# A change to a kernel

A Trainium2 kernel in Tile. Each change is traced through the code before it is run; then its result is given, and at the end why.

## The inputs

From the reference program:

~~~python
D_MODEL = 2048
BATCH = 1
SEQ = 512
DEPTH = 1
DEC_BATCH = 1
DEC_SEQ = 32
PAST_LEN = 128
CHUNK = 64
Q_BLOCK = 128
HGRN_HEADS = 8
HGRN_DK = 128
HGRN_DV = 128
D_HGRN = HGRN_HEADS * HGRN_DK
MLA_HEADS = 8
Q_LORA = 512
KV_LORA = 256
QK_NOPE = 128
QK_ROPE = 64
V_HEAD = 128
D_MLA = MLA_HEADS * V_HEAD
D_MIX = D_HGRN + D_MLA
D_IN = 4 * D_HGRN + Q_LORA + KV_LORA + QK_ROPE
SPLITS = [D_HGRN, 2 * D_HGRN, 3 * D_HGRN, 4 * D_HGRN, 4 * D_HGRN + Q_LORA, 4 * D_HGRN + Q_LORA + KV_LORA]
D_FF = 5632
CONV_W = 3
ROPE_THETA = 10000.0
LN_EPS = 1e-5
RMS_EPS = 1e-6
ALPHA = (2.0 * DEPTH) ** 0.25
BETA = (8.0 * DEPTH) ** -0.25
kernel_name = "hymba_hgrn2_mla_convffn_stream_step"
_drawn_inputs = setup_inputs
def setup_inputs(seed: int = 0) -> dict:
    key = jax.random.key(seed)
    ks = jax.random.split(key, 32)
    def nrm(k, shape, scale):
        return jax.random.normal(k, shape, dtype=jnp.float32) * scale
    return {
        "x_prompt": nrm(ks[0], (BATCH, SEQ, D_MODEL), 1.0),
        "x_sample": nrm(ks[1], (DEC_BATCH, DEC_SEQ, D_MODEL), 1.0),
        "cache_kv_latent": nrm(ks[2], (DEPTH, DEC_BATCH, PAST_LEN, KV_LORA), 1.0),
        "cache_k_rope": nrm(ks[3], (DEPTH, DEC_BATCH, PAST_LEN, QK_ROPE), 1.0),
        "state_hgrn": nrm(ks[4], (DEPTH, DEC_BATCH, HGRN_HEADS, HGRN_DK, HGRN_DV), 0.5),
        "cache_ffn_conv": nrm(ks[5], (DEPTH, DEC_BATCH, CONV_W - 1, D_FF), 1.0),
        "lb_param": nrm(ks[6], (DEPTH + 1, D_HGRN), 1.0),
        "ln_in_g": 1.0 + nrm(ks[7], (D_MODEL,), 0.02),
        "ln_in_b": nrm(ks[8], (D_MODEL,), 0.02),
        "w_in": nrm(ks[9], (DEPTH, D_MODEL, D_IN), D_MODEL ** -0.5),
        "hgrn_norm_g": 1.0 + nrm(ks[10], (DEPTH, D_HGRN), 0.02),
        "q_a_g": 1.0 + nrm(ks[11], (DEPTH, Q_LORA), 0.02),
        "w_q_b": nrm(ks[12], (DEPTH, Q_LORA, MLA_HEADS * (QK_NOPE + QK_ROPE)), Q_LORA ** -0.5),
        "kv_a_g": 1.0 + nrm(ks[13], (DEPTH, KV_LORA), 0.02),
        "w_kv_b": nrm(ks[14], (DEPTH, KV_LORA, MLA_HEADS * (QK_NOPE + V_HEAD)), KV_LORA ** -0.5),
        "w_out": nrm(ks[15], (DEPTH, D_MIX, D_MODEL), BETA * D_MIX ** -0.5),
        "ln1_g": 1.0 + nrm(ks[16], (DEPTH, D_MODEL), 0.02),
        "ln1_b": nrm(ks[17], (DEPTH, D_MODEL), 0.02),
        "w_ffn_up": nrm(ks[18], (DEPTH, D_MODEL, D_FF), D_MODEL ** -0.5),
        "w_ffn_gate": nrm(ks[19], (DEPTH, D_MODEL, D_FF), D_MODEL ** -0.5),
        "conv_w": nrm(ks[20], (DEPTH, CONV_W, D_FF), CONV_W ** -0.5),
        "conv_b": nrm(ks[21], (DEPTH, D_FF), 0.02),
        "w_ffn_down": nrm(ks[22], (DEPTH, D_FF, D_MODEL), BETA * D_FF ** -0.5),
        "ln2_g": 1.0 + nrm(ks[23], (DEPTH, D_MODEL), 0.02),
        "ln2_b": nrm(ks[24], (DEPTH, D_MODEL), 0.02),
    }
def setup_inputs(seed=0):
    import zlib
    import numpy as np
    out = dict(_drawn_inputs(seed))
    spreads = {}
    factors = {'cache_k_rope': 2.694,
     'hgrn_norm_g': 8.0,
     'q_a_g': 8.0,
     'kv_a_g': 2.69,
     'ln1_g': 2.781,
     'ln1_b': 2.706,
     'conv_b': 8.0,
     'ln2_g': 2.87,
     'ln2_b': 2.837}
    for name, (base, spread) in spreads.items():
        noise = np.random.default_rng([zlib.crc32(name.encode()), seed]).standard_normal(out[name].shape)
        drawn = base * np.exp(spread * noise) if base else spread * noise
        out[name] = __import__('jax').numpy.asarray(drawn.astype(out[name].dtype))
    for name, factor in factors.items():
        out[name] = (out[name] * factor).astype(out[name].dtype)
    return out
~~~

## The kernel

This version passes the check below. Parts that the changes do not touch are left out, as marked.

~~~python
from contextlib import ExitStack
import concourse.bass as bass
import concourse.tile as tile
from concourse import bass_utils, mybir
from concourse._compat import with_exitstack
F32 = mybir.dt.float32
R = mybir.dt.float32r
I32 = mybir.dt.int32
AF = mybir.ActivationFunctionType
ALU = mybir.AluOpType
AX = mybir.AxisListType
PSUM = bass.MemoryType.PSUM
P = 128
D = 2048
KD = D // P
TP = 512
TS = 32
T = TP + TS
HT = T // 2
PAST = 128
NK = TP + PAST + TS
HEADS = 8
D_IN = 4928
F_FF = 5632
NF = F_FF // P
ALPHA = 2.0 ** 0.25
LN_EPS = 1e-5
RMS_EPS = 1e-6
SCALE = 192 ** -0.5
C_LNIN_G, C_LNIN_B, C_LN1_G, C_LN1_B, C_LN2_G, C_LN2_B = (16 * i for i in range(6))
C_HG = 96
C_QAG = 104
C_KVG = 108
C_LBA = 110
C_LBB = 118
C_CW0, C_CW1, C_CW2, C_CB = (126 + NF * i for i in range(4))
C_HIST = 126 + 4 * NF
N_PAR = C_HIST + 4 * NF
TOK = [(0, 128), (128, 256), (256, 384), (384, 512), (416, 544)]
LEVELS = [1, 2, 4, 8, 16, 32, 64]
@with_exitstack
def tile_encoder_step(ctx, tc, xp, xs, w_in, w_q_b, w_kv_b, w_out, w_up, w_gate, w_down,
                      par_d, latp_d, krp_d, st_d, ident_d, cos_d, sin_d, amask_d, hmask_d,
                      y_d, lat_d, kr_d, stp_d, sts_d, conv_d):
    nc = tc.nc
    V, A, G, PE = nc.vector, nc.scalar, nc.gpsimd, nc.tensor
    const = ctx.enter_context(tc.tile_pool(name="const", bufs=1))
    wp = ctx.enter_context(tc.tile_pool(name="wp", bufs=3))
    ap = ctx.enter_context(tc.tile_pool(name="ap", bufs=KD))
    dram = ctx.enter_context(tc.tile_pool(name="dram", bufs=1, space=bass.MemoryType.DRAM))
    h0_dr = [dram.tile([P, T], F32, name=f"h0d{k}", tag=f"h0d{k}") for k in range(KD)]
    cat_dr = [dram.tile([P, 2, T], F32, name=f"catd{k}", tag=f"catd{k}") for k in range(KD // 2)]
    par = const.tile([P, N_PAR], F32, name="par")
    ident = const.tile([P, P], F32, name="ident")
    ones = const.tile([P, 1], F32, name="ones")
    nhalf = const.tile([P, 5], F32, name="nhalf")
    lb = const.tile([P, 8], F32, name="lb")
    oml = const.tile([P, 8], F32, name="oml")
    def col(c):
        return par[:, c:c + 1]
    def halves(x):
        return x.rearrange("p (j c) -> p j c", j=2)
    def load_raw(src, kc, ncols):
        raw = wp.tile([P, 1024], F32, name="raw", tag="raw")
        rv = raw[:, :kc * ncols].rearrange("p (k c) -> p k c", k=kc)
        nc.sync.dma_start(rv, src)
        return rv
    def split_w(rv, kc, ncols, views=None):
        wh = wp.tile([P, 1024], R, name="wh", tag="wh")
        wl = wp.tile([P, 1024], R, name="wl", tag="wl")
        hv = wh[:, :kc * ncols].rearrange("p (k c) -> p k c", k=kc)
        lv = wl[:, :kc * ncols].rearrange("p (k c) -> p k c", k=kc)
        for src, dst in (views or [(lambda t: t, lambda t: t)]):
            A.activation(dst(hv), src(rv), AF.Copy)
            V.tensor_tensor(out=dst(lv), in0=src(rv), in1=dst(hv).bitcast(F32), op=ALU.subtract)
        return hv, lv
    def piece(src, kc, ncols):
        return split_w(load_raw(src, kc, ncols), kc, ncols)
    def mm3(ps, w, wcols, a, hs, first, last):
        wh, wl = w
        ah, al = a
        prods = ((wh, ah), (wh, al), (wl, ah))
        for i, (ww, aa) in enumerate(prods):
            for j in hs:
                PE.matmul(ps[:, j, :HT], ww[:, wcols[0]:wcols[1]], aa[:, j * HT:(j + 1) * HT],
                          start=first and i == 0, stop=last and i == 2, skip_group_check=True)
    def gemm(tiles, pieces, act, nk, kc=4, korder=None):
        ks = korder or list(range(nk))
        for kk in range(nk // kc):
            wh, wl = pieces(ks[kk * kc] // kc)
            for t, ps in enumerate(tiles):
                for k in range(kc):
                    kg = ks[kk * kc + k]
                    mm3(ps, (wh[:, kg % kc], wl[:, kg % kc]), (t * P, t * P + P), act(kg), (0, 1),
                        kk == 0 and k == 0, kk == nk // kc - 1 and k == kc - 1)
    def split_act(src, bufs=None, pool=None, th="aH", tl="aL", h_eng=None, n=T):
        pool = pool or ap
        h = pool.tile([P, n], R, name=th, tag=th, **({"bufs": bufs} if bufs else {}))
        l = pool.tile([P, n], R, name=tl, tag=tl, **({"bufs": bufs} if bufs else {}))
        if h_eng == "v":
            V.tensor_copy(h, src)
        else:
            A.activation(h, src, AF.Copy)
        V.tensor_tensor(out=l, in0=src, in1=h.bitcast(F32), op=ALU.subtract)
        return h, l
    def tok_sums(ps, src):
        for j, (a, b) in enumerate(TOK):
            PE.matmul(ps[:, j:j + 1], src[:, a:b], ones, start=True, stop=True)
    def tok_bcast(ps, r):
        for j in range(4):
            PE.matmul(ps[:, j * P:(j + 1) * P], r[:, j:j + 1].to_broadcast([P, P]), ident, start=True, stop=True)
        PE.matmul(ps[:, 512:544], r[:, 4:5].to_broadcast([P, P]), ident[:, 96:128], start=True, stop=True)
    def rsqrt_cols(dst, src, n, scale, eps, tmp):
        V.tensor_scalar(out=tmp, in0=src, scalar1=scale, scalar2=eps, op0=ALU.mult, op1=ALU.add)
        G.tensor_tensor(out=dst, in0=tmp, in1=nhalf[:, :n], op=ALU.pow)
    ph1 = ExitStack()
    psm = ph1.enter_context(tc.tile_pool(name="psm", bufs=2, space=PSUM))
    aH, aL = [], []
    with tc.tile_pool(name="p0", bufs=1) as p0, tc.tile_pool(name="ps0", bufs=2, space=PSUM) as ps0:
        xt = []
        for j in range(5):
            n = P if j < 4 else TS
            x_t = p0.tile([P, D], F32, name=f"x{j}", tag=f"x{j}")
            src = xp[j * P:(j + 1) * P, :] if j < 4 else xs
            for q in range(2):
                nc.sync.dma_start(x_t[:n, q * 1024:(q + 1) * 1024], src[:, q * 1024:(q + 1) * 1024])
            xt.append(x_t)
        G.dma_start(ident, ident_d)
        G.dma_start(par, par_d)
        V.memset(ones, 1.0)
        V.memset(nhalf, -0.5)
        for j in range(5):
            n = P if j < 4 else TS
            x_t = xt[j]
            st = p0.tile([P, 4, 6], F32, name="st", tag="st", bufs=2)
            mv = p0.tile([P, 2], F32, name="mv", tag="mv", bufs=2)
            rs = p0.tile([P, 2], F32, name="rs", tag="rs", bufs=2)
            for q in range(4):
                V.bn_stats(out=st[:n, q], in_=x_t[:n, q * 512:(q + 1) * 512])
            V.bn_aggr(out=mv[:n], in_=st[:n])
            G.tensor_scalar(out=rs[:n, 0:1], in0=mv[:n, 1:2], scalar1=1.0, scalar2=LN_EPS, op0=ALU.mult, op1=ALU.add)
            G.tensor_tensor(out=rs[:n, 1:2], in0=rs[:n, 0:1], in1=nhalf[:n, 0:1], op=ALU.pow)
            V.tensor_scalar(out=x_t[:n], in0=x_t[:n], scalar1=mv[:n, 0:1], scalar2=rs[:n, 1:2],
                            op0=ALU.subtract, op1=ALU.mult)
        for k in range(KD):
            tp = ps0.tile([P, 1024], F32, name="tp", tag="tp")
            for j in range(5):
                n = P if j < 4 else TS
                PE.transpose(tp[:, j * P:j * P + n], xt[j][:n, k * P:(k + 1) * P], ident[:n, :n])
            h0 = p0.tile([P, T], F32, name="h0", tag="h0", bufs=3)
            A.activation(h0, tp[:, :T], AF.Identity, bias=col(C_LNIN_B + k), scale=col(C_LNIN_G + k))
            h, l = split_act(h0, h_eng="v")
            aH.append(h)
            aL.append(l)
            G.dma_start(h0_dr[k], h0)
        la, lbx, le = (p0.tile([P, 8], F32, name=f"lbt{i}", tag=f"lbt{i}") for i in range(3))
        a_, b_ = par[:, C_LBA:C_LBA + 8], par[:, C_LBB:C_LBB + 8]
        V.tensor_tensor(out=lbx, in0=a_, in1=b_, op=ALU.max)
        V.tensor_tensor(out=la, in0=a_, in1=lbx, op=ALU.subtract)
        V.tensor_tensor(out=le, in0=b_, in1=lbx, op=ALU.subtract)
        A.activation(la, la, AF.Exp)
        A.activation(le, le, AF.Exp)
        V.tensor_tensor(out=lbx, in0=la, in1=le, op=ALU.add)
        V.reciprocal(lbx, lbx)
        V.tensor_tensor(out=lb, in0=la, in1=lbx, op=ALU.mult)
        V.tensor_tensor(out=oml, in0=le, in1=lbx, op=ALU.mult)
    def act(k):
        return aH[k], aL[k]
    pss = ph1.enter_context(tc.tile_pool(name="pss", bufs=1, space=PSUM))
    hp = ph1.enter_context(tc.tile_pool(name="hp", bufs=6))
    def main_tile():
        return psm.tile([P, 2, 512], F32, name="main", tag="main")
    def sw_tile():
        return pss.tile([P, 1024], F32, name="sw", tag="sw")
    def s1_tile():
        return pss.tile([P, 512], F32, name="s1", tag="s1", bufs=2)
    def hold(t):
        return t[:, :, :HT]
    w_in_k = w_in.rearrange("(k p) c -> p k c", p=P)
    def in_pieces(c0, n):
        return lambda kk: piece(w_in_k[:, kk * 4:kk * 4 + 4, c0:c0 + n], 4, n)
    def head_pieces(h, s0):
        return in_pieces(h * 512 + s0 * P, 256)
    hq, hf, hi, hgate = {}, {}, {}, {}
    def head_qf(h):
        tiles = [main_tile(), main_tile()]
        gemm(tiles, head_pieces(h, 0), act, KD)
        q = hp.tile([P, T], F32, name="hproj", tag="hproj")
        A.activation(halves(q), hold(tiles[0]), AF.Copy)
        f = hp.tile([P, T], F32, name="hproj", tag="hproj")
        A.activation(halves(f), hold(tiles[1]), AF.Sigmoid)
        V.tensor_scalar(out=f, in0=f, scalar1=oml[:, h:h + 1], scalar2=lb[:, h:h + 1], op0=ALU.mult, op1=ALU.add)
        hq[h], hf[h] = q, f
    def head_ig(h):
        tiles = [main_tile(), main_tile()]
        gemm(tiles, head_pieces(h, 2), act, KD)
        i = hp.tile([P, T], F32, name="hproj", tag="hproj")
        A.activation(halves(i), hold(tiles[0]), AF.Copy)
        g = hp.tile([P, T], F32, name="hproj", tag="hproj")
        A.activation(halves(g), hold(tiles[1]), AF.Sigmoid)
        V.tensor_tensor(out=halves(g), in0=halves(g), in1=hold(tiles[1]), op=ALU.mult)
        hi[h], hgate[h] = i, g
    with tc.tile_pool(name="mp", bufs=1) as mp:
        cos = mp.tile([P, T], F32, name="cos")
        sin = mp.tile([P, T], F32, name="sin")
        amask = mp.tile([64, 2, 64], F32, name="amask")
        krs = mp.tile([P, NK], F32, name="krs")
# ... lines 208 to 212 left out
        def tt():
            return mp.tile([P, T], F32, name="t", tag="t", bufs=7)
# ... lines 215 to 227 left out
        def rms_fin(sq, n):
            ps = s1_tile()
            tok_sums(ps, sq)
            r0 = mp.tile([P, 5], F32, name="r0", tag="r0", bufs=2)
            r1 = mp.tile([P, 5], F32, name="r1", tag="r1", bufs=2)
            rsqrt_cols(r1, ps[:, :5], 5, 1.0 / n, RMS_EPS, r0)
            rb = sw_tile()
            tok_bcast(rb, r1)
            return rb
        def rope(x, dst_parts):
            sw = tt()
            for b in range(2):
                o = b * 64
                G.dma_start(sw[o:o + 32, :], x[o + 32:o + 64, :])
                G.dma_start(sw[o + 32:o + 64, :], x[o:o + 32, :])
            V.tensor_tensor(out=x, in0=x, in1=cos, op=ALU.mult)
            V.tensor_tensor(out=sw, in0=sw, in1=sin, op=ALU.mult)
            for dst, a, b in dst_parts:
                V.tensor_tensor(out=dst, in0=x[:, a:b], in1=sw[:, a:b], op=ALU.add)
        cq_sq = []
        cqx = []
        tiles = [main_tile(), main_tile()]
        gemm(tiles, in_pieces(4096, 256), act, KD)
        sq, xs_ = rms(tiles, 512, 0, None)
        cqx += xs_
        tiles = [main_tile(), main_tile()]
        gemm(tiles, in_pieces(4096 + 256, 256), act, KD)
        for ps in tiles:
# ... lines 256 to 261 left out
        rb = rms_fin(sq, 512)
# ... lines 263 to 269 left out
        tiles = [main_tile(), main_tile()]
        gemm(tiles, in_pieces(4096 + 512, 256), act, KD)
        sq, xs_ = rms(tiles, 256, 0, None)
        rb = rms_fin(sq, 256)
        latH, latL = [], []
        for k in range(2):
            lx = mp.tile([P, NK], F32, name="lx", tag="lx", bufs=2)
# ... lines 277 to 287 left out
        for kk in range(2):
            rv = load_raw(w_in_k[:, kk * 8:kk * 8 + 8, 4096 + 768:4096 + 832], 8, 64)
            wh = wp.tile([P, 1024], R, name="wh", tag="wh")
            wl = wp.tile([P, 1024], R, name="wl", tag="wl")
# ... lines 292 to 306 left out
        VT = [(0, 128), (128, 256), (256, 384), (384, 512), (512, 640), (544, 672)]
        def proj_pair(pr):
            ws = []
            for kk in range(2):
                rv = load_raw(w_q_k[:, kk * 2:kk * 2 + 2, pr * 384:(pr + 1) * 384], 2, 384)
                r4 = lambda t: t.rearrange("p k (h c) -> p k h c", h=2)
                ws.append(split_w(rv, 2, 384, [
                    (lambda t: r4(t)[:, :, :, 0:128], lambda t: t[:, :, 0:256].rearrange("p k (h c) -> p k h c", h=2)),
                    (lambda t: r4(t)[:, :, :, 128:192], lambda t: t[:, :, 256:384].rearrange("p k (h c) -> p k h c", h=2)),
                ]))
            qs = []
            for t in (2, 0, 1):
                ps = main_tile()
                for k in range(4):
                    wh, wl = ws[k // 2]
                    mm3(ps, (wh[:, k % 2], wl[:, k % 2]), (t * P, t * P + P), (qaH[k], qaL[k]), (0, 1), k == 0, k == 3)
                x = tt()
                A.activation(halves(x), hold(ps), AF.Copy)
                if t == 2:
                    rope(x, [(x, 0, T)])
                qs.append(x)
            qr, qn = qs[0], qs[1:]
            wkh, wkl = piece(w_kv_k[:, :, pr * 512:(pr + 1) * 512], 2, 512)
            kn = []
            for h in range(2):
                ps = main_tile()
                for k in range(2):
                    for i, (w, a) in enumerate(((wkh, latH), (wkh, latL), (wkl, latH))):
                        for j in range(2):
                            PE.matmul(ps[:, j, :336], w[:, k, h * 256:h * 256 + 128], a[k][:, j * 336:(j + 1) * 336],
                                      start=k == 0 and i == 0, stop=k == 1 and i == 2, skip_group_check=True)
                x = mp.tile([P, NK], F32, name="kn", tag="kn", bufs=2)
                A.activation(halves(x), ps[:, :, :336], AF.Copy)
                kn.append(x)
            vt = mp.tile([P, 6, 2, P], F32, name="vt", tag="vt")
            for g in range(3):
                ps = main_tile()
                for j in range(2):
                    a, b = VT[g * 2 + j]
                    for k in range(2):
                        for i, (w, l) in enumerate(((wkh, latH), (wkh, latL), (wkl, latH))):
                            PE.matmul(ps[:, j, :256], l[k][:, a:b],
                                      w[:, k, :].rearrange("p (h c) -> p h c", h=2)[:, :, 128:256],
                                      start=k == 0 and i == 0, stop=k == 1 and i == 2)
                A.activation(vt[:, 2 * g:2 * g + 2].rearrange("p j h c -> p j (h c)"), ps[:, :, :256], AF.Copy)
            return qn, qr, kn, vt
        def softmax(sc, n, nq, keys):
            mx = mp.tile([P, 2], F32, name="mx", tag="mx", bufs=2)
            rs = mp.tile([P, 2], F32, name="rsum", tag="rsum", bufs=2)
            p = mp.tile([P, 2, 512], F32, name="p", tag="p", bufs=2)
# ... lines 357 to 366 left out
        def attend(pr, qn, qr, kn, vt):
            o = mp.tile([P, 2, T], F32, name="o", tag="o")
            for b in range(4):
                nk = (b + 1) * P
                q0 = b * P
                sc = sw_tile().rearrange("p (j c) -> p j c", j=2)
                for j in range(2):
                    PE.matmul(sc[:, j, :nk], qn[j][:, q0:q0 + P], kn[j][:, :nk], start=True, stop=False)
                    PE.matmul(sc[:, j, :nk], qr[j * 64:(j + 1) * 64, q0:q0 + P], krs[j * 64:(j + 1) * 64, :nk],
                              start=False, stop=True)
                V.tensor_tensor(out=sc[:64, :, q0 + 64:nk], in0=sc[:64, :, q0 + 64:nk], in1=amask, op=ALU.add)
                p = softmax(sc[:, :, :nk], 2, P, nk)
                pT = []
                for j in range(2):
                    tp = s1_tile()
                    for k in range(b + 1):
                        PE.transpose(tp[:, k * P:(k + 1) * P], p[:, j, k * P:(k + 1) * P], ident)
                    t = mp.tile([P, 512], F32, name="pT", tag="pT", bufs=2)
                    A.activation(t[:, :nk], tp[:, :nk], AF.Copy)
                    pT.append(t)
                po = s1_tile()
                for j in range(2):
                    for k in range(b + 1):
                        PE.matmul(po[:, j * P:(j + 1) * P], vt[:, k, j, :], pT[j][:, k * P:(k + 1) * P],
                                  start=k == 0, stop=k == b)
                A.activation(o[:, :, q0:q0 + P], po[:, :256].rearrange("p (j c) -> p j c", j=2), AF.Copy)
            sc = sw_tile()
            for j in range(2):
                s = slice(j * 32, j * 32 + 32)
                PE.matmul(sc[s, :160], qn[j][:, TP:T], kn[j][:, TP:NK], start=True, stop=False,
                          tile_position=(0, j * 32), skip_group_check=True)
                PE.matmul(sc[s, :160], qr[j * 64:(j + 1) * 64, TP:T], krs[j * 64:(j + 1) * 64, TP:NK],
                          start=False, stop=True, tile_position=(j * 64, j * 32), skip_group_check=True)
            p = softmax(sc[:64, :160].rearrange("p (j c) -> p j c", j=1), 1, 64, 160)
            tp = s1_tile()
            PE.transpose(tp[:, 0:64], p[:64, 0, 0:128], ident[:64, :64])
            PE.transpose(tp[:, 64:128], p[:64, 0, 32:160], ident[:64, :64])
            t = mp.tile([P, 512], F32, name="pT", tag="pT", bufs=2)
            A.activation(t[:, :P], tp[:, :P], AF.Copy)
            po = s1_tile()
            for j in range(2):
                PE.matmul(po[:, j * 32:(j + 1) * 32], vt[:, 4, j, :], t[:, j * 32:(j + 1) * 32], start=True, stop=False)
                PE.matmul(po[:, j * 32:(j + 1) * 32], vt[96:128, 5, j, :], t[96:128, 64 + j * 32:96 + j * 32],
                          start=False, stop=True, tile_position=(96, 0))
            A.activation(o[:, :, TP:T], po[:, :64].rearrange("p (j c) -> p j c", j=2), AF.Copy)
            G.dma_start(cat_dr[4 + pr], o)
        head_qf(0)
        cur = proj_pair(0)
        filler = [lambda: head_ig(0), None, None]
        for pr in range(4):
            attend(pr, *cur)
            if pr < 3:
                cur = proj_pair(pr + 1)
            if pr == 0:
                head_ig(0)
            elif pr == 1:
                head_qf(1)
    with tc.tile_pool(name="gp", bufs=1) as gp:
        hm = gp.tile([P, T + 272 * 7], I32, name="hm")
        G.dma_start(hm, hmask_d)
        attnT = [gp.tile([P, T], F32, name=f"attnT{i}", tag=f"attnT{i}") for i in range(2)]
        for t in attnT:
            G.memset(t, 0.0)
        def recurrence(h):
            q, f, v, gate = hq[h], hf[h], hi[h], hgate[h]
            at = attnT[h % 2]
            s0 = gp.tile([P, P], F32, name="s0", tag="s0", bufs=2)
            nc.sync.dma_start(s0, st_d[h])
            Kp = gp.tile([P, T], F32, name="Kp", tag="Kp", bufs=2)
            Qp = gp.tile([P, T], F32, name="Qp", tag="Qp", bufs=2)
            G.tensor_scalar(out=Kp, in0=f, scalar1=-1.0, scalar2=1.0, op0=ALU.mult, op1=ALU.add)
            V.tensor_tensor(out=Qp, in0=q, in1=f, op=ALU.mult)
            dps = sw_tile()
            for j, (a, b) in enumerate(TOK):
                t0 = a if j < 4 else TP
                PE.matmul(dps[:, t0:b], Kp[:, a:b], q[:, t0:b], start=True, stop=True)
            V.copy_predicated(out=at, mask=hm[:, :T], data=dps[:, :T])
            tot = f
            for li, m in enumerate(LEVELS):
                n = T if m <= 16 else TP
                nb = n // (2 * m)
                Qv = Qp[:, :n].rearrange("p (b w m) -> p b w m", w=2, m=m)
                Kv = Kp[:, :n].rearrange("p (b w m) -> p b w m", w=2, m=m)
                Av = at[:, :n].rearrange("p (b w m) -> p b w m", w=2, m=m)
                Tv = tot[:, :n // m].rearrange("p (b w) -> p b w", w=2)
                ps = s1_tile()
                bt = 64 // m
                for j, (a, b) in enumerate(TOK[:5 if m <= 16 else 4]):
                    if j < 4:
                        PE.matmul(ps[:, j * 64:(j + 1) * 64], Kp[:, a:b], Qv[:, j * bt:(j + 1) * bt, 1, :],
                                  start=True, stop=True)
                    else:
                        PE.matmul(ps[:, 256:272], Kp[:, a:b], Qv[:, 4 * bt:nb, 1, :], start=True, stop=True)
                V.copy_predicated(out=Av[:, :, 1, :],
                                  mask=hm[:, T + 272 * li:T + 272 * li + n // 2].rearrange("p (b m) -> p b m", m=m),
                                  data=ps[:, :n // 2].rearrange("p (b m) -> p b m", m=m))
                V.tensor_tensor(out=Qv[:, :, 1, :], in0=Qv[:, :, 1, :], in1=Tv[:, :, 0:1].to_broadcast([P, nb, m]),
                                op=ALU.mult)
                G.tensor_tensor(out=Kv[:, :, 0, :], in0=Kv[:, :, 0, :], in1=Tv[:, :, 1:2].to_broadcast([P, nb, m]),
                                op=ALU.mult)
                nt = gp.tile([P, 272], F32, name="tot", tag="tot", bufs=3)
                G.tensor_tensor(out=nt[:, :nb], in0=Tv[:, :, 0], in1=Tv[:, :, 1], op=ALU.mult)
                if m == 16:
                    tots = nt
                tot = nt
            kT = gp.tile([P, 5, P], F32, name="kT", tag="kT", bufs=1)
            vT = gp.tile([P, 5, P], F32, name="vT", tag="vT", bufs=1)
            for src, dst in ((v, vT), (Kp, kT)):
                tp = sw_tile()
                for j, (a, b) in enumerate(TOK):
                    PE.transpose(tp[:, j * P:(j + 1) * P], src[:, a:b], ident)
                A.activation(dst.rearrange("p j c -> p (j c)"), tp[:, :640], AF.Copy)
            ss = s1_tile()
            for c in range(4):
                PE.matmul(ss[:, c * P:(c + 1) * P], kT[:, c], vT[:, c], start=True, stop=True)
            S = [None]
            for c in range(4):
                sc = gp.tile([P, P], F32, name="S", tag="S", bufs=5)
                if c == 0:
                    V.tensor_copy(sc, ss[:, 0:P])
                else:
                    V.scalar_tensor_tensor(out=sc, in0=S[c], scalar=tot[:, c:c + 1], in1=ss[:, c * P:(c + 1) * P],
                                           op0=ALU.mult, op1=ALU.add)
                S.append(sc)
            G.dma_start(stp_d[h], S[4])
            ss = s1_tile()
            PE.matmul(ss[:, :P], kT[96:128, 4], vT[96:128, 4], start=True, stop=True, tile_position=(96, 0))
            s1o = gp.tile([P, P], F32, name="s1o", tag="s1o", bufs=2)
            V.scalar_tensor_tensor(out=s1o, in0=s0, scalar=tots[:, 16:17], in1=ss[:, :P], op0=ALU.mult, op1=ALU.add)
            G.dma_start(sts_d[h], s1o)
            ops_ = sw_tile()
            for c in range(4):
                cs = slice(c * P, (c + 1) * P)
                PE.matmul(ops_[:, cs], vT[:, c], at[:, cs], start=True, stop=c == 0)
                if c:
                    PE.matmul(ops_[:, cs], S[c], Qp[:, cs], start=False, stop=True)
            PE.matmul(ops_[:, TP:T], vT[:, 4], at[:, TP:T], start=True, stop=False)
            PE.matmul(ops_[:, TP:T], s0, Qp[:, TP:T], start=False, stop=True)
            o = gp.tile([P, T], F32, name="og", tag="og", bufs=2)
            sq = gp.tile([P, T], F32, name="sqg", tag="sqg", bufs=1)
            A.activation(o, ops_[:, :T], AF.Copy)
            A.activation(sq, o, AF.Square)
            ps = s1_tile()
            tok_sums(ps, sq)
            r0 = gp.tile([P, 5], F32, name="r0", tag="r0", bufs=2)
            r1 = gp.tile([P, 5], F32, name="r1", tag="r1", bufs=2)
            rsqrt_cols(r1, ps[:, :5], 5, 1.0 / P, RMS_EPS, r0)
            rb = sw_tile()
            tok_bcast(rb, r1)
            V.scalar_tensor_tensor(out=o, in0=o, scalar=col(C_HG + h), in1=rb[:, :T], op0=ALU.mult, op1=ALU.mult)
            V.tensor_tensor(out=o, in0=o, in1=gate, op=ALU.mult)
            G.dma_start(cat_dr[h // 2][:, h % 2, :], o)
        recurrence(0)
        head_ig(1)
        recurrence(1)
        for h in range(2, HEADS):
            head_qf(h)
            head_ig(h)
            recurrence(h)
    ph1.close()
    psA = ctx.enter_context(tc.tile_pool(name="psA", bufs=2, space=PSUM))
    zp = ctx.enter_context(tc.tile_pool(name="zp", bufs=KD))
    seq = [0]
    def acc_tile():
        seq[0] += 1
        return psA.tile([P, 2, 512], F32, name="acc", tag=f"acc{(seq[0] - 1) // 2 % 2}")
    def layer_norm(pool, z, n_first, finish):
        pass
    w_out_k = w_out.rearrange("(k p) c -> p k c", p=P)
    class Norm:
        def __init__(self, pool):
            self.pool, self.s1, self.s2, self.c, self.z = pool, None, None, None, []
        def wide(self, tag, bufs=1):
            return self.pool.tile([P, T], F32, name=tag, tag=tag, bufs=bufs)
        def small(self, tag):
            return self.pool.tile([P, 5], F32, name=tag, tag=tag, bufs=1)
        def sq(self, z):
            d = self.wide("n_d", 2)
            V.tensor_tensor(out=d, in0=z, in1=self.cb, op=ALU.subtract)
            A.activation(d, d, AF.Square)
            if self.s2 is None:
                self.s2 = d
                self.s2 = self.wide("n_s2")
                V.tensor_copy(self.s2, d)
            else:
                V.tensor_tensor(out=self.s2, in0=self.s2, in1=d, op=ALU.add)
        def add(self, z):
            self.z.append(z)
            n = len(self.z)
            if n == 1:
                self.s1 = self.wide("n_s1")
                G.tensor_scalar(out=self.s1, in0=z, scalar1=1.0, scalar2=None, op0=ALU.mult)
            else:
                (V if n == KD else G).tensor_tensor(out=self.s1, in0=self.s1, in1=z, op=ALU.add)
            if n == KD // 2:
                ps = acc_tile().rearrange("p j c -> p (j c)")
                tok_sums(ps, self.s1)
                self.ct = self.small("n_ct")
                V.tensor_scalar(out=self.ct, in0=ps[:, :5], scalar1=2.0 / D, scalar2=None, op0=ALU.mult)
                ps = acc_tile().rearrange("p j c -> p (j c)")
                tok_bcast(ps, self.ct)
                self.cb = self.wide("n_cb")
                V.tensor_copy(self.cb, ps[:, :T])
                for zz in self.z:
                    self.sq(zz)
            elif n > KD // 2:
                self.sq(z)
        def stats(self):
            ps = acc_tile().rearrange("p j c -> p (j c)")
            tok_sums(ps, self.s1)
            tok_sums(ps[:, 5:10], self.s2)
            mu, dm, m2, va, rs = (self.small(f"n_{t}") for t in ("mu", "dm", "m2", "va", "rs"))
            V.tensor_scalar(out=mu, in0=ps[:, :5], scalar1=1.0 / D, scalar2=None, op0=ALU.mult)
            V.tensor_tensor(out=dm, in0=mu, in1=self.ct, op=ALU.subtract)
            V.tensor_tensor(out=m2, in0=dm, in1=dm, op=ALU.mult)
            V.scalar_tensor_tensor(out=va, in0=ps[:, 5:10], scalar=1.0 / D, in1=m2, op0=ALU.mult, op1=ALU.subtract)
            V.tensor_scalar(out=va, in0=va, scalar1=1.0, scalar2=LN_EPS, op0=ALU.mult, op1=ALU.add)
            G.tensor_tensor(out=rs, in0=va, in1=nhalf, op=ALU.pow)
            ps = acc_tile().rearrange("p j c -> p (j c)")
            tok_bcast(ps, mu)
            self.mub = self.wide("n_cb")
            A.activation(self.mub, ps[:, :T], AF.Copy)
            ps = acc_tile().rearrange("p j c -> p (j c)")
            tok_bcast(ps, rs)
            self.rsb = self.wide("n_s1")
            A.activation(self.rsb, ps[:, :T], AF.Copy)
    x1H, x1L, ys = [], [], []
    with tc.tile_pool(name="wo", bufs=1) as wo:
        cH, cL = {}, {}
        for k in list(range(8, 16)) + list(range(8)):
            cx = wo.tile([P, T], F32, name="cx", tag="cx", bufs=4)
            nc.sync.dma_start(cx, cat_dr[k // 2][:, k % 2, :])
            cH[k], cL[k] = split_act(cx)
        nrm = Norm(wo)
        zt = []
        for g in range(8):
            tiles = [acc_tile(), acc_tile()]
            gemm(tiles, lambda kk: piece(w_out_k[:, kk * 4:kk * 4 + 4, g * 256:(g + 1) * 256], 4, 256),
                 lambda k: (cH[k], cL[k]), KD, korder=list(range(8, 16)) + list(range(8)))
            for t in range(2):
                k = 2 * g + t
                z = zp.tile([P, T], F32, name="z", tag="z")
                nc.sync.dma_start(z, h0_dr[k])
                V.scalar_tensor_tensor(out=halves(z), in0=halves(z), scalar=ALPHA, in1=hold(tiles[t]),
                                       op0=ALU.mult, op1=ALU.add)
                zt.append(z)
                nrm.add(z)
        nrm.stats()
        for k in range(KD):
            z = zt[k]
            V.tensor_tensor(out=z, in0=z, in1=nrm.mub, op=ALU.subtract)
            V.tensor_tensor(out=z, in0=z, in1=nrm.rsb, op=ALU.mult)
            x1 = wo.tile([P, T], F32, name="x1", tag="x1", bufs=3)
            A.activation(x1, z, AF.Identity, bias=col(C_LN1_B + k), scale=col(C_LN1_G + k))
            h, l = split_act(x1)
            x1H.append(h)
            x1L.append(l)
            y = zp.tile([P, T], F32, name="z", tag="z")
            G.tensor_scalar(out=y, in0=x1, scalar1=ALPHA, scalar2=None, op0=ALU.mult)
            ys.append(y)
    w_up_k = w_up.rearrange("(k p) c -> p k c", p=P)
    w_gate_k = w_gate.rearrange("(k p) c -> p k c", p=P)
    w_down_k = w_down.rearrange("(k p) c -> p k c", p=P)
    def x1act(k):
        return x1H[k], x1L[k]
    with tc.tile_pool(name="ff", bufs=1) as ff:
        uc = ff.tile([P, NF, 4], F32, name="uc")
        hid = {}
        def up_pair(p):
            ups = [acc_tile(), acc_tile()]
            gemm(ups, lambda kk: piece(w_up_k[:, kk * 4:kk * 4 + 4, p * 256:(p + 1) * 256], 4, 256), x1act, KD)
            sil = []
            for t in range(2):
                fi = 2 * p + t
                ext = ff.tile([P, 548], F32, name="ext", tag="ext", bufs=2)
                G.tensor_scalar(out=ext.rearrange("p (a b) -> p a b", a=2)[:, 0:1, 0:2],
                                in0=par[:, C_HIST + 4 * fi:C_HIST + 4 * fi + 2].rearrange("p (a b) -> p a b", a=1),
                                scalar1=1.0, scalar2=None, op0=ALU.mult)
                G.tensor_scalar(out=ext[:, 514:516], in0=par[:, C_HIST + 4 * fi + 2:C_HIST + 4 * fi + 4],
                                scalar1=1.0, scalar2=None, op0=ALU.mult)
                A.activation(ext[:, 2:546].rearrange("p (j c) -> p j c", c=272)[:, :, :240], ups[t][:, :, :240], AF.Copy)
                A.activation(ext.rearrange("p (j c) -> p j c", c=274)[:, :, 242:274], ups[t][:, :, 240:272], AF.Copy)
                G.tensor_scalar(out=uc[:, fi, 0:2], in0=ext[:, 512:514], scalar1=1.0, scalar2=None, op0=ALU.mult)
                G.tensor_scalar(out=uc[:, fi, 2:4], in0=ext[:, 546:548], scalar1=1.0, scalar2=None, op0=ALU.mult)
                a = ff.tile([P, 546], F32, name="a", tag="a", bufs=2)
                A.activation(a, ext[:, 2:548], AF.Identity, bias=col(C_CB + fi), scale=col(C_CW2 + fi))
                V.scalar_tensor_tensor(out=a, in0=ext[:, 1:547], scalar=col(C_CW1 + fi), in1=a, op0=ALU.mult, op1=ALU.add)
                V.scalar_tensor_tensor(out=a, in0=ext[:, 0:546], scalar=col(C_CW0 + fi), in1=a, op0=ALU.mult, op1=ALU.add)
                s = ff.tile([P, T], F32, name="sil", tag="sil", bufs=2)
# ... lines 656 to 660 left out
            for t in range(2):
                V.tensor_tensor(out=halves(sil[t]), in0=halves(sil[t]), in1=hold(gts[t]), op=ALU.mult)
                hid[2 * p + t] = split_act(sil[t], bufs=7, pool=ff, th="hH", tl="hL")
        def down(g, done=None):
            for c in range(8):
                tiles = [acc_tile(), acc_tile()]
                gemm(tiles, lambda kk: piece(w_down_k[:, g * 4:g * 4 + 4, c * 256:(c + 1) * 256], 4, 256),
                     lambda k: hid[g * 4 + k], 4)
                for t in range(2):
                    y = ys[2 * c + t]
                    V.tensor_tensor(out=halves(y), in0=halves(y), in1=hold(tiles[t]), op=ALU.add)
                    if done:
                        done(y)
# ... lines 674 to 704 left out
        main = (s // (2 * m) == tt // (2 * m)) & ((s // m) % 2 == 0)
# ... lines 706 to 711 left out
    return (np.eye(P, dtype=np.float32), np.ascontiguousarray(cos), np.ascontiguousarray(sin), amask,
            np.ascontiguousarray(hmask))
_OUTS = [("y", (D, T)), ("lat", (256, T)), ("kr", (64, T)), ("stp", (HEADS, P, P)), ("sts", (HEADS, P, P)),
# ... lines 715 to 718 left out
    def cols(a):
        return a.reshape(-1, P).T
# ... lines 721 to 727 left out
    ident, cos, sin, amask, hmask = _tables()
# ... lines 729 to 737 left out
def _unpack(o):
    import numpy as np
    c = np.ascontiguousarray
    y, lat, kr, conv = o["y"].T, o["lat"].T, o["kr"].T, o["conv"]
    conv = conv.transpose(2, 1, 0).reshape(4, F_FF)
    return (c(y[None, :TP]), c(y[None, TP:]), c(lat[None, None, :TP]), c(kr[None, None, :TP]), o["stp"][None, None],
            c(conv[None, None, :2]), c(lat[None, None, TP:]), c(kr[None, None, TP:]), o["sts"][None, None],
            c(conv[None, None, 2:]))
def kernel(**inputs):
    import concourse.bacc as bacc
    from concourse.bass_utils import run_bass_kernel_spmd
    nc = bacc.Bacc("TRN2", target_bir_lowering=False, num_devices=1)
    arrays = _arrays(inputs)
    args = [nc.dram_tensor(n, a.shape, mybir.dt.from_np(a.dtype), kind="ExternalInput").ap()
            for n, a in arrays.items()]
    args += [nc.dram_tensor("out_" + n, s, F32, kind="ExternalOutput").ap() for n, s in _OUTS]
    with tile.TileContext(nc) as tc:
        tile_encoder_step(tc, *args)
    r = run_bass_kernel_spmd(nc, [arrays], core_ids=[0])
    return _unpack({n: r.results[0]["out_" + n] for n, _ in _OUTS})
~~~

## The check

Each version is built for the chip and then run in the instruction-level simulator with its race detector on. The run must end, and the outputs must be finite and agree with the reference within bounds. A version can fail by a data race, a semaphore race, a deadlock, NaN or inf, wrong values, a read of memory that it has not written, or a refusal by the build. The simulator fills memory that was never written with NaN and refuses most reads of bytes that still belong to an earlier tile. Tile gives a tile its slot at its first write; tiles of one tag take their slots in the order in which the code first writes them, while other ready work may be reordered; a deadlock over slots is found when the kernel is built.

## Change 1, to the kernel above

~~~diff
--- before.py
+++ after.py
@@ -37,6 +37,7 @@
 C_HIST = 126 + 4 * NF
 N_PAR = C_HIST + 4 * NF
 TOK = [(0, 128), (128, 256), (256, 384), (384, 512), (416, 544)]
+CAT_ORDER = list(range(8, 16)) + list(range(8))
 LEVELS = [1, 2, 4, 8, 16, 32, 64]
 @with_exitstack
 def tile_encoder_step(ctx, tc, xp, xs, w_in, w_q_b, w_kv_b, w_out, w_up, w_gate, w_down,
@@ -114,34 +115,43 @@
         V.tensor_scalar(out=tmp, in0=src, scalar1=scale, scalar2=eps, op0=ALU.mult, op1=ALU.add)
         G.tensor_tensor(out=dst, in0=tmp, in1=nhalf[:, :n], op=ALU.pow)
     ph1 = ExitStack()
-    psm = ph1.enter_context(tc.tile_pool(name="psm", bufs=2, space=PSUM))
+    psm = ctx.enter_context(tc.tile_pool(name="psm", bufs=2, space=PSUM))
     aH, aL = [], []
     with tc.tile_pool(name="p0", bufs=1) as p0, tc.tile_pool(name="ps0", bufs=2, space=PSUM) as ps0:
         xt = []
         for j in range(5):
+            xt.append(p0.tile([P, D], F32, name=f"x{j}", tag=f"x{j}"))
+        for j in (4, 0, 1, 2, 3):
             n = P if j < 4 else TS
-            x_t = p0.tile([P, D], F32, name=f"x{j}", tag=f"x{j}")
             src = xp[j * P:(j + 1) * P, :] if j < 4 else xs
             for q in range(2):
-                nc.sync.dma_start(x_t[:n, q * 1024:(q + 1) * 1024], src[:, q * 1024:(q + 1) * 1024])
-            xt.append(x_t)
+                nc.sync.dma_start(xt[j][:n, q * 1024:(q + 1) * 1024], src[:, q * 1024:(q + 1) * 1024])
         G.dma_start(ident, ident_d)
         G.dma_start(par, par_d)
         V.memset(ones, 1.0)
         V.memset(nhalf, -0.5)
-        for j in range(5):
+        for j in (4, 0, 1, 2, 3):
             n = P if j < 4 else TS
             x_t = xt[j]
-            st = p0.tile([P, 4, 6], F32, name="st", tag="st", bufs=2)
-            mv = p0.tile([P, 2], F32, name="mv", tag="mv", bufs=2)
-            rs = p0.tile([P, 2], F32, name="rs", tag="rs", bufs=2)
-            for q in range(4):
-                V.bn_stats(out=st[:n, q], in_=x_t[:n, q * 512:(q + 1) * 512])
-            V.bn_aggr(out=mv[:n], in_=st[:n])
-            G.tensor_scalar(out=rs[:n, 0:1], in0=mv[:n, 1:2], scalar1=1.0, scalar2=LN_EPS, op0=ALU.mult, op1=ALU.add)
+            mv = p0.tile([P, 2], F32, name="mv", tag="mv", bufs=5)
+            rs = p0.tile([P, 2], F32, name="rs", tag="rs", bufs=5)
+            if j in (1, 4):
+                junk = p0.tile([P, D], F32, name="junk", tag="junk", bufs=1)
+                A.activation(junk[:n], x_t[:n], AF.Copy, accum_out=rs[:n, 0:1])
+                V.tensor_scalar(out=mv[:n, 0:1], in0=rs[:n, 0:1], scalar1=1.0 / D, scalar2=None, op0=ALU.mult)
+                V.tensor_scalar(out=rs[:n, 1:2], in0=rs[:n, 0:1], scalar1=-1.0 / D, scalar2=None, op0=ALU.mult)
+                A.activation(junk[:n], x_t[:n], AF.Square, bias=rs[:n, 1:2], accum_out=mv[:n, 1:2])
+                vs = 1.0 / D
+            else:
+                st = p0.tile([P, 4, 6], F32, name="st", tag="st", bufs=2)
+                for q in range(4):
+                    V.bn_stats(out=st[:n, q], in_=x_t[:n, q * 512:(q + 1) * 512])
+                V.bn_aggr(out=mv[:n], in_=st[:n])
+                vs = 1.0
+            G.tensor_scalar(out=rs[:n, 0:1], in0=mv[:n, 1:2], scalar1=vs, scalar2=LN_EPS, op0=ALU.mult, op1=ALU.add)
             G.tensor_tensor(out=rs[:n, 1:2], in0=rs[:n, 0:1], in1=nhalf[:n, 0:1], op=ALU.pow)
-            V.tensor_scalar(out=x_t[:n], in0=x_t[:n], scalar1=mv[:n, 0:1], scalar2=rs[:n, 1:2],
-                            op0=ALU.subtract, op1=ALU.mult)
+            (G if j in (0, 4) else V).tensor_scalar(out=x_t[:n], in0=x_t[:n], scalar1=mv[:n, 0:1], scalar2=rs[:n, 1:2],
+                                                    op0=ALU.subtract, op1=ALU.mult)
         for k in range(KD):
             tp = ps0.tile([P, 1024], F32, name="tp", tag="tp")
             for j in range(5):
@@ -412,23 +422,27 @@
             G.dma_start(cat_dr[4 + pr], o)
         head_qf(0)
         cur = proj_pair(0)
-        filler = [lambda: head_ig(0), None, None]
         for pr in range(4):
             attend(pr, *cur)
             if pr < 3:
                 cur = proj_pair(pr + 1)
-            if pr == 0:
+            if pr == 1:
                 head_ig(0)
-            elif pr == 1:
+            elif pr == 3:
                 head_qf(1)
+    w_out_k = w_out.rearrange("(k p) c -> p k c", p=P)
+    def out_group(tiles, g, cH, cL):
+        gemm(tiles, lambda kk: piece(w_out_k[:, kk * 4:kk * 4 + 4, g * 256:(g + 1) * 256], 4, 256),
+             lambda k: (cH[k], cL[k]), KD, korder=CAT_ORDER)
     with tc.tile_pool(name="gp", bufs=1) as gp:
         hm = gp.tile([P, T + 272 * 7], I32, name="hm")
         G.dma_start(hm, hmask_d)
         attnT = [gp.tile([P, T], F32, name=f"attnT{i}", tag=f"attnT{i}") for i in range(2)]
         for t in attnT:
             G.memset(t, 0.0)
-        def recurrence(h):
-            q, f, v, gate = hq[h], hf[h], hi[h], hgate[h]
+        rec = {}
+        def levels(h):
+            q, f = hq[h], hf[h]
             at = attnT[h % 2]
             s0 = gp.tile([P, P], F32, name="s0", tag="s0", bufs=2)
             nc.sync.dma_start(s0, st_d[h])
@@ -469,6 +483,10 @@
                 if m == 16:
                     tots = nt
                 tot = nt
+            rec[h] = Kp, Qp, tot, tots, at, s0
+        def finish(h):
+            v, gate = hi[h], hgate[h]
+            Kp, Qp, tot, tots, at, s0 = rec[h]
             kT = gp.tile([P, 5, P], F32, name="kT", tag="kT", bufs=1)
             vT = gp.tile([P, 5, P], F32, name="vT", tag="vT", bufs=1)
             for src, dst in ((v, vT), (Kp, kT)):
@@ -495,44 +513,64 @@
             V.scalar_tensor_tensor(out=s1o, in0=s0, scalar=tots[:, 16:17], in1=ss[:, :P], op0=ALU.mult, op1=ALU.add)
             G.dma_start(sts_d[h], s1o)
             ops_ = sw_tile()
-            for c in range(4):
+            for c, (ta, tb) in enumerate(TOK):
                 cs = slice(c * P, (c + 1) * P)
-                PE.matmul(ops_[:, cs], vT[:, c], at[:, cs], start=True, stop=c == 0)
+                st = S[c] if c < 4 else s0
+                PE.matmul(ops_[:, cs], at[:, ta:tb], vT[:, c], start=True, stop=c == 0)
                 if c:
-                    PE.matmul(ops_[:, cs], S[c], Qp[:, cs], start=False, stop=True)
-            PE.matmul(ops_[:, TP:T], vT[:, 4], at[:, TP:T], start=True, stop=False)
-            PE.matmul(ops_[:, TP:T], s0, Qp[:, TP:T], start=False, stop=True)
-            o = gp.tile([P, T], F32, name="og", tag="og", bufs=2)
-            sq = gp.tile([P, T], F32, name="sqg", tag="sqg", bufs=1)
-            A.activation(o, ops_[:, :T], AF.Copy)
-            A.activation(sq, o, AF.Square)
-            ps = s1_tile()
-            tok_sums(ps, sq)
+                    PE.matmul(ops_[:, cs], Qp[:, ta:tb], st, start=False, stop=True)
+            o3 = ops_[:, :640].rearrange("p (c v) -> p c v", c=5)
+            sq = gp.tile([P, 5, P], F32, name="sqg", tag="sqg", bufs=1)
+            A.activation(sq, o3, AF.Square)
             r0 = gp.tile([P, 5], F32, name="r0", tag="r0", bufs=2)
             r1 = gp.tile([P, 5], F32, name="r1", tag="r1", bufs=2)
-            rsqrt_cols(r1, ps[:, :5], 5, 1.0 / P, RMS_EPS, r0)
-            rb = sw_tile()
-            tok_bcast(rb, r1)
-            V.scalar_tensor_tensor(out=o, in0=o, scalar=col(C_HG + h), in1=rb[:, :T], op0=ALU.mult, op1=ALU.mult)
-            V.tensor_tensor(out=o, in0=o, in1=gate, op=ALU.mult)
-            G.dma_start(cat_dr[h // 2][:, h % 2, :], o)
-        recurrence(0)
+            V.reduce_sum(out=r0, in_=sq, axis=AX.X)
+            rsqrt_cols(r1, r0, 5, 1.0 / P, RMS_EPS, r0)
+            on = gp.tile([P, 5, P], F32, name="on", tag="on", bufs=1)
+            V.tensor_tensor(out=on, in0=o3, in1=r1[:, :, None].to_broadcast([P, 5, P]), op=ALU.mult)
+            tp = sw_tile()
+            for c in range(4):
+                PE.transpose(tp[:, c * P:(c + 1) * P], on[:, c], ident)
+            PE.transpose(tp[:, TP:TP + P], on[:, 4], ident)
+            o = gp.tile([P, T], F32, name="og", tag="og", bufs=2)
+            V.scalar_tensor_tensor(out=o[:, :TP], in0=tp[:, :TP], scalar=col(C_HG + h), in1=gate[:, :TP],
+                                   op0=ALU.mult, op1=ALU.mult)
+            V.scalar_tensor_tensor(out=o[:, TP:], in0=tp[:, TP + 96:TP + 128], scalar=col(C_HG + h), in1=gate[:, TP:],
+                                   op0=ALU.mult, op1=ALU.mult)
+            if h < HEADS - 1:
+                G.dma_start(cat_dr[h // 2][:, h % 2, :], o)
+            else:
+                cH[h], cL[h] = split_act(o)
+        cH, cL = {}, {}
+        levels(0)
+        levels(1)
         head_ig(1)
-        recurrence(1)
+        finish(0)
+        head_qf(2)
+        finish(1)
         for h in range(2, HEADS):
-            head_qf(h)
+            if h > 2:
+                head_qf(h)
+            levels(h)
+            if h > 2:
+                finish(h - 1)
             head_ig(h)
-            recurrence(h)
+        finish(HEADS - 1)
+        for k in CAT_ORDER[:-1]:
+            cx = gp.tile([P, T], F32, name="cx", tag="cx", bufs=4)
+            nc.sync.dma_start(cx, cat_dr[k // 2][:, k % 2, :])
+            cH[k], cL[k] = split_act(cx)
+        wo_tiles = [main_tile(), main_tile()]
+        out_group(wo_tiles, 0, cH, cL)
     ph1.close()
     psA = ctx.enter_context(tc.tile_pool(name="psA", bufs=2, space=PSUM))
     zp = ctx.enter_context(tc.tile_pool(name="zp", bufs=KD))
     seq = [0]
     def acc_tile():
         seq[0] += 1
-        return psA.tile([P, 2, 512], F32, name="acc", tag=f"acc{(seq[0] - 1) // 2 % 2}")
-    def layer_norm(pool, z, n_first, finish):
-        pass
-    w_out_k = w_out.rearrange("(k p) c -> p k c", p=P)
+        if (seq[0] - 1) // 2 % 2:
+            return main_tile()
+        return psA.tile([P, 2, 512], F32, name="acc", tag="acc")
     class Norm:
         def __init__(self, pool):
             self.pool, self.s1, self.s2, self.c, self.z = pool, None, None, None, []
@@ -592,17 +630,14 @@
             A.activation(self.rsb, ps[:, :T], AF.Copy)
     x1H, x1L, ys = [], [], []
     with tc.tile_pool(name="wo", bufs=1) as wo:
-        cH, cL = {}, {}
-        for k in list(range(8, 16)) + list(range(8)):
-            cx = wo.tile([P, T], F32, name="cx", tag="cx", bufs=4)
-            nc.sync.dma_start(cx, cat_dr[k // 2][:, k % 2, :])
-            cH[k], cL[k] = split_act(cx)
         nrm = Norm(wo)
         zt = []
         for g in range(8):
-            tiles = [acc_tile(), acc_tile()]
-            gemm(tiles, lambda kk: piece(w_out_k[:, kk * 4:kk * 4 + 4, g * 256:(g + 1) * 256], 4, 256),
-                 lambda k: (cH[k], cL[k]), KD, korder=list(range(8, 16)) + list(range(8)))
+            if g:
+                tiles = [acc_tile(), acc_tile()]
+                out_group(tiles, g, cH, cL)
+            else:
+                tiles = wo_tiles
             for t in range(2):
                 k = 2 * g + t
                 z = zp.tile([P, T], F32, name="z", tag="z")
~~~

### Trace

1. The diff, in order.
 - `CAT_ORDER`: constant, 8..15 then 0..7.
 - `psm` moves from `ph1` to `ctx`, so its PSUM banks stay held to the end.
 - Prologue: x tiles loaded in order 4, 0..3. Blocks 1 and 4 get statistics on ScalarE with `accum_out` and a new `junk` tile; `mv` and `rs` go to 5 bufs. Normalisation of blocks 0 and 4 moves to GpSimd.
 - Attention loop: `head_ig(0)` moves to pr 1, `head_qf(1)` to pr 3; `filler` is dropped.
 - `w_out_k` moves earlier, with a new helper `out_group`.
 - `recurrence` becomes `levels` and `finish`, joined by `rec[h]`.
 - `finish`: output transposed in `ops_`, `reduce_sum`, tile `on`, transposes back; head 7 goes straight to `split_act`.
 - Schedule: `levels(0)`, `levels(1)`, `head_ig(1)`, `finish(0)`, and so on; `cx` loads and group 0 move into `gp`.
 - `acc_tile` alternates `psA` tag `acc` with `main`; `layer_norm` goes.
 - `wo` loop: group 0 uses `wo_tiles`.

2. PSUM banks. A `main` tile is [P, 2, 512] fp32, 4 KiB, two banks; two bufs make 4. In the prologue `ps0` has two [P, 1024] tiles, 4 banks: 8 in all. In phase 1 `sw` is 2 banks and `s1` is two of 1: 4 + 4 = 8. Afterwards `psA` has one tag with 2 bufs, 4 banks, next to the 4 of `psm`: 8. This fits the 8 banks exactly.

3. Prologue. For j = 4, n = 32: the Copy writes `junk[:32]` and the sum into `rs[:, 0:1]`; `mv[:, 0:1]` becomes the mean, `rs[:, 1:2]` the negated mean; Square with that bias sums squared deviations into `mv[:, 1:2]`, and `vs = 1.0 / D` makes it a variance. Then `rs[:, 0:1]` and `rs[:, 1:2]` are rewritten after those reads, an order that Tile's dependency tracking keeps. GpSimd only touches SBUF here. Each operand is written before it is read. `junk` adds 8 KiB against a prologue of roughly 160 KiB, below the roughly 208 usable.

4. Does the `hproj` tag (bufs=6) survive the new schedule? First writes run q0 f0 i0 g0 q1 f1: six slots. i1, g1 in `head_ig(1)` need q0, f0, whose last reads are in `levels(0)` (`Kp`, `Qp`, `dps`, and `tot = f` at the first level), earlier in code. q2, f2 can take q1, f1, done with `levels(1)`, also earlier. i2, g2 can take i0, g0, read in `finish(0)`. q3, f3 can take i1, g1 after `finish(1)`. In the steady state `head_qf(4)` can take q3, f3 after `levels(3)`, or i2, g2 after `finish(2)`. No request waits for later code.

5. The other tiles carried through `rec[h]`: `Kp`, `Qp` and `s0` each have bufs=2. Heads 0 and 1 hold both; `levels(2)` follows `finish(0)` and `finish(1)`. `levels(3)` comes before `finish(2)` and takes the slot that head 1 gave back. `attnT` alternates by `h % 2`, so `at` of head 2 is written after head 0's last read. These suffice.

6. `tot` and `tots` are also carried. Their tile is `nt = gp.tile([P, 272], F32, name="tot", tag="tot", bufs=3)`. The hunk headers before and after that line (new start minus old start is 14 on both sides) show that it is unchanged, so bufs is still 3. Seven `nt` tiles are written per head; call head 0's t0..t6 and head 1's u0..u6.
 In `levels(0)`: t1 is computed from t0, t2 from t1. At m=16 (the fifth level) `tots = nt` keeps t4. t5 is computed from t4, and t6 from t5. At t6 the three slots hold t4, t5, t6, so this just fits. After the last level t5 is finished with; t4 and t6 are put in `rec[0]`.

7. When do t4 and t6 end? t6 is read by `scalar=tot[:, c:c + 1]` for c = 1..3, and t4 by `scalar=tots[:, 16:17]`. Both are now in `finish(0)`, behind `levels(1)`. A tile's release depends on all its accessors, so both slots stay taken until those instructions run.

8. Head 1, first trip (m=1): the level reads `tot = f`, and u0 goes into the single free slot, t5's. Second trip (m=2): u1 is `Tv[:, :, 0] * Tv[:, :, 1]` with `Tv` a view of u0. u0 must stay while u1 is made, so u1 needs a second slot. The slots hold t4, t6 and u0. u1 can only start once `finish(0)` has released t4 or t6.

9. Can the scheduler bring `finish(0)` forward to free them? Other ready work may be moved, so its needs are followed. The transposes into `sw` need `dps` of head 1 first-written and released, which happens; `vT` and `kT` can be filled. Then comes `ss = s1_tile()`, tag `s1`, bufs=2, and tiles of a tag are first written in code order. Ahead of it stand all seven `ps = s1_tile()` of `levels(1)`.
 Levels m=1 and m=2 write theirs. At m=4 the matmul into `ps` can run, since `Kp` and `Qp` were multiplied at m=2 by u0. But at m=4 the products `Qv[:, :, 1, :] * Tv` and `Kv[:, :, 0, :] * Tv` read u1, which has no slot. At m=8 the matmul reads `Kp` and `Qv` after those products, so its `s1` tile is never written. `ss` of `finish(0)` stands behind that tile in tag order.

10. The circle therefore closes: u1 waits for t4 or t6; t6 waits for the S chain and t4 for `s1o`, both of which read an `ss` in `s1`; those wait for head 1's m=8 `ps`; that waits for u1. `head_ig(1)` between the two calls frees none of them. In the earlier order `recurrence(0)` read t4 and t6 before u0 was requested, so the three slots were enough there. The same shape would recur at `levels(3)` before `finish(2)`.

11. The remaining places, briefly. `finish` operands: `on` reads one PSUM tensor (`o3`) and SBUF `r1`; the gating reads PSUM `tp` and SBUF `gate`. One PSUM tensor input each, which is what the Trainium skill's PSUM page allows VectorE. `tp = sw_tile()` follows the last read of `o3`, so the single `sw` buffer serves. For c=4 rows 96..127 are tokens 512..543, and `tp[:, TP + 96:TP + 128]` picks them; the other rows are finite and unused.
 `CAT_ORDER[:-1]` omits 7, the one chunk not sent to DRAM, and `cH[7]` comes from `finish(7)`. The 16 `aH` slots are freed by `head_ig(7)`, issued before. `gp` with the four `cx` tiles is near 54 KiB, total about 177 KiB.

12. Weighing. Banks, spaces, projection slots, values and operands hold where printed. The `tot` tag does not: two of three slots are held across `levels(1)`, which itself needs two, and the `s1` order bars `finish(0)` from overtaking. It does not depend on timing, and deadlocks over slots are found when the kernel is built, ahead of any simulated value. The forecast is a deadlock at the build.

Verdict before the run: it deadlocks (chance of passing: 4 in 100).

### Result

The version deadlocked.

~~~text
DeadlockException: Deadlock detected!
Tile s0_4110 (needed by I-4111, InstDMACopy from kernel.py::448) is waiting for a slot of tag 's0' (without tag= or offset=, a tile's tag is its name) of pool 'gp' (bufs=2); all of that tag's slots are held by s0_3360, s0_3448.
Tile cx_7502 (needed by I-7503, InstDMACopy from kernel.py::561) is waiting for a slot of tag 'cx' (without tag= or offset=, a tile's tag is its name) of pool 'gp' (bufs=4); all of that tag's slots are held by cx_7478, cx_7484, cx_7490, cx_7496.
Tile tot_3481 (needed by I-3482, InstTensorTensor from kernel.py::482) is waiting for a slot of tag 'tot' (without tag= or offset=, a tile's tag is its name) of pool 'gp' (bufs=3); all of that tag's slots are held by tot_3426, tot_3446, tot_3470.
Tile Qp_4113 (needed by I-4115, InstTensorTensor from kernel.py::452) is waiting for a slot of tag 'Qp' (without tag= or offset=, a tile's tag is its name) of pool 'gp' (bufs=2); all of that tag's slots are held by Qp_3363, Qp_3451.
Tile hproj_4418 (needed by I-4419, InstActivation from kernel.py::210) is waiting for a slot of tag 'hproj' (without tag= or offset=, a tile's tag is its name) of pool 'hp' (bufs=6); all of that tag's slots are held by hproj_2616, hproj_3754, hproj_3756, hproj_4041, hproj_4043, hproj_4416.
Tile wh_4587 (needed by I-4589, InstActivation from kernel.py::75) is waiting for a slot of tag 'wh' (without tag= or offset=, a tile's tag is its name) of pool 'wp' (bufs=3); all of that tag's slots are held by wh_4425, wh_4479, wh_4533.
Tile main_4422 (needed by I-4453, InstMatmult from kernel.py::86) is waiting for a slot of tag 'main' (without tag= or offset=, a tile's tag is its name) of pool 'psm' (bufs=2); all of that tag's slots are held by main_4199, main_4421.
Tile raw_4906 (needed by I-4907, InstDMACopy from kernel.py::67) is waiting for a slot of tag 'raw' (without tag= or offset=, a tile's tag is its name) of pool 'wp' (bufs=3); all of that tag's slots are held by raw_4585, raw_4798, raw_4852.
[cut]
~~~

## Trying a fix

Steps 6 to 10 found this fault. `tot_3481`, wanted at `kernel.py::482` with `bufs=3`, is u1; holders `tot_3426`, `tot_3446` and `tot_3470` are t4, t6 and u0. A repair must supply two carried slots plus the three a level chain needs: five.

~~~diff
--- before.py
+++ after.py
@@ -479,5 +479,5 @@
                 G.tensor_tensor(out=Kv[:, :, 0, :], in0=Kv[:, :, 0, :], in1=Tv[:, :, 1:2].to_broadcast([P, nb, m]),
                                 op=ALU.mult)
-                nt = gp.tile([P, 272], F32, name="tot", tag="tot", bufs=3)
+                nt = gp.tile([P, 272], F32, name="tot", tag="tot", bufs=5)
                 G.tensor_tensor(out=nt[:, :nb], in0=Tv[:, :, 0], in1=Tv[:, :, 1], op=ALU.mult)
                 if m == 16:
~~~

With five slots, t4 and t6 stay held while u4, u5 and u6 coexist, which is the peak; `levels(3)` before `finish(2)` peaks alike. `levels(1)` then ends without `finish(0)`, and the waits on `s0`, `Qp`, `hproj` and `cx` should clear behind it. Two more tiles cost about 2.1 KiB, against roughly 177 of 208 KiB. The remaining risk is a build or value fault in the rewritten prologue or `finish`, which the deadlock hid. Chance of passing: 88 in 100.

The patched version passed the check.

The run confirms that five slots end the deadlock and that the rewritten prologue, `finish` and schedule pass the check with them; the patched version was not run on a chip. The patch cures the fault for the check, adds no order and gives up no part of the change, only about 2.1 KiB per partition of SBUF. The try's "must supply" five goes too far. With four slots only u6 would wait for t4 or t6, and none of the seven `ps` tiles of `levels(1)` waits for u6, so by the rule on first writes `finish(0)` could come forward and free a slot. Four slots were not run. Five hold the whole peak without that help. Other repairs are open in the printed code, such as a separate tag for the two carried tiles.

## Why change 1 failed

The deciding rule is that a tag has only `bufs` slots, each kept until all its tile's accessors are done: Tile's rule, borne out by the message. Which tiles hold the slots is read from the order of the writes. That `finish(0)` cannot overtake rests on the settled rule on first writes.

In the passing kernel `recurrence(0)` read both carried tiles before head 1 needed their slots, so three sufficed.

On a chip. The build stops while the instructions are being ordered, so no program exists and nothing reaches a chip.

The trace in hindsight. The forecast was right, by the true cause; steps 6 to 10 decided it.

One false detail, in step 6: "new start minus old start is 14 on both sides". The hunk before the `nt` line starts at 412 and 422, a difference of 10; it grows by 27 - 23 = 4, and only the hunk after, 469 and 483, starts at 14. The conclusion that `bufs` is still 3 stands, and the message prints it. The two slots that step 12 gives `levels(1)` are its need at m=2; its peak is three, as step 6 counts for head 0.

The trace named no other separate fault. The `s1` ordering in step 9 is not printed in the message. The pass of the patched version settles, in the simulator, the doubts about operands, spaces and values.

To carry over. When a routine is split so that a second item's first half runs before the first item's second half, count for each tag the tiles carried across plus those the running chain needs at once, and compare the sum with `bufs`. A sum within `bufs` is enough for that tag. A larger sum deadlocks only if the instructions that would free a carried tile cannot run before the waiting write; follow their needs, the first-write order of other tags included, to find out.
